# A change to a kernel

A Trainium2 kernel in raw Bass. Each change is traced through the code before it is run; then its result is given, and at the end why.

## The inputs

From the reference program:

~~~python
D_MODEL = 1024
BATCH = 1
SEQ = 256
DEPTH = 2
HEAD_DIM = 64
EPS = 1e-6
N_BRANCH = 3
CONV_WIDTH = D_MODEL
CONV_KERNEL = 31
RET_HEADS = 4
RET_QK_DIM = D_MODEL // RET_HEADS
RET_V_DIM = 2 * RET_QK_DIM
RET_CHUNK = 128
RET_THETA = 10000.0
ATTN_HEADS = D_MODEL // HEAD_DIM
ATTN_KV_HEADS = 4
ATTN_WINDOW = 128
ATTN_BLOCK = 128
ROPE_THETA = 500000.0
ROPE_DIM = HEAD_DIM // 4
IN_SPLITS = (
    2 * CONV_WIDTH,
    CONV_WIDTH,
    RET_HEADS * RET_QK_DIM,
    RET_HEADS * RET_QK_DIM,
    RET_HEADS * RET_V_DIM,
    RET_HEADS * RET_V_DIM,
    ATTN_HEADS * HEAD_DIM,
    ATTN_KV_HEADS * HEAD_DIM,
    ATTN_KV_HEADS * HEAD_DIM,
    ATTN_HEADS * HEAD_DIM,
    N_BRANCH * D_MODEL,
)
IN_WIDTH = sum(IN_SPLITS)
D_MIX = D_MODEL
N_Q_HEADS = 8
N_KV_HEADS = 2
GQA_GROUP = N_Q_HEADS // N_KV_HEADS
D_ATTN = N_Q_HEADS * HEAD_DIM
D_KV = N_KV_HEADS * HEAD_DIM
WINDOW = 128
ATT_BLOCK = 128
N_BUCKETS = 32
MAX_DISTANCE = 128
D_CONV = D_MIX // 4
CONV_WIDTH_2 = 3
def setup_inputs(seed=0):
    out = dict(first_inputs(seed))
    for name, value in second_inputs(seed + 1).items():
        if name != "x":
            out[name + "_2"] = value
    return out
def setup_inputs(seed=0):
    import zlib
    import numpy as np
    out = dict(_drawn_inputs(seed))
    spreads = {}
    factors = {'conv_b': 4.766,
     'conv_ln_g': 7.603,
     'conv_ln_b': 8.0,
     'q_norm_g': 8.0,
     'k_norm_g': 8.0,
     'attn_sink': 8.0,
     'norm1_g_2': 6.029,
     'norm2_g_2': 8.0,
     'q_norm_g_2': 8.0,
     'k_norm_g_2': 8.0,
     'attn_sink_2': 22.073,
     'sgu_b_2': 8.0,
     'out_norm_g_2': 6.944}
    for name, (base, spread) in spreads.items():
        noise = np.random.default_rng([zlib.crc32(name.encode()), seed]).standard_normal(out[name].shape)
        drawn = base * np.exp(spread * noise) if base else spread * noise
        out[name] = __import__('jax').numpy.asarray(drawn.astype(out[name].dtype))
    for name, factor in factors.items():
        out[name] = (out[name] * factor).astype(out[name].dtype)
    return out
~~~

## The kernel

This version passes the check below. Parts that the changes do not touch are left out, as marked.

~~~python
import numpy as np
from contextlib import ExitStack
import concourse.bass as bass
from concourse import mybir
F32 = mybir.dt.float32
F32R = mybir.dt.float32r
U32 = mybir.dt.uint32
ACT = mybir.ActivationFunctionType
ALU = mybir.AluOpType
AX = mybir.AxisListType
P = 128
DEPTH = 2
# ... lines 13 to 123 left out
class Steps:
# ... lines 125 to 130 left out
    def wait(self, n=None):
        self.engine.wait_ge(self.sem, self.n if n is None else n)
# ... lines 133 to 135 left out
def arena(nc, base):
    at = [base]
    def place(name, shape, dtype=F32, offset=None):
# ... lines 139 to 141 left out
        if offset is None:
# ... lines 143 to 149 left out
CONSTS = dict(ident=128, cosr=256, sinr=256, mask=512, pos=512, neg=512, cosa=16, sina=16, iota=128, caus=128)
# ... lines 151 to 165 left out
def first_layer(nc, env, l, inp):
# ... lines 167 to 170 left out
    n1 = COFF["iota"][0]
# ... lines 172 to 217 left out
    with ExitStack() as cx:
        psA = cx.enter_context(nc.psum_tensor("f_psA", [P, 4, CH], F32))
        psS = cx.enter_context(nc.psum_tensor("f_psS", [P, 4, CH], F32))
        names = """in_x in_par in_bg raw0 raw1 hi_ready lo_ready unit_done acc_read small_ready small_read
            dve_step pool_step const_ready par_ready x_sq x_rstd x_norm h_hi_ready tanh_ready g_t
# ... lines 223 to 225 left out
        S = {n: cx.enter_context(nc.semaphore("f_" + n)) for n in names}
# ... lines 227 to 249 left out
        with nc.Block() as block:
# ... lines 251 to 271 left out
            def _(pe):
# ... lines 273 to 292 left out
                for s in steps:
# ... lines 294 to 307 left out
                    elif kind == "A":
# ... lines 309 to 317 left out
                        for v in range(s["nu"]):
# ... lines 319 to 322 left out
                            for t in range(NT):
                                for k in range(4):
                                    kt = (4 * v + k) % KT
                                    ts_ = slice(t * P, (t + 1) * P)
# ... lines 327 to 359 left out
                    elif name == "attn_start":
                        def scores(p):
                            if p:
                                pe.wait_ge(S["s_masked"], p)
                            for hh in range(2):
                                r = slice(64 * hh, 64 * hh + 64)
# ... lines 366 to 435 left out
            def _(act):
                converted = [0]
                def heads(upto):
                    while converted[0] <= min(upto, U1 - 1):
# ... lines 440 to 443 left out
                        nc.scalar.activation(w_hi[:, u % NW, :], raw[:, u % NRAW, :], ACT.Copy).then_inc(S["hi_ready"], 1)
                        converted[0] += 1
                def half_tanh(n):
# ... lines 447 to 449 left out
                    nc.scalar.activation(tmp[:, q % 4, :], psA[:, n % 4, :], ACT.Tanh, scale=0.5).then_inc(S["tanh_ready"], 1)
                def cast_heads(first, dst, banks):
                    for b in range(banks):
                        act.wait_ge(S["small_ready"], first + b + 1)
                        nc.scalar.activation(dst[:, 2 * b:2 * b + 2, :], psS[:, (first + b) % 4, :].rearrange("p (a n) -> p a n", a=2),
                                             ACT.Copy, scale=0.5).then_inc(S["act_hi"], 1)
# ... lines 456 to 461 left out
                for kt in range(KT):
                    act.wait_ge(S["small_ready"], small["norm"] + kt // 2 + 1)
                    nc.scalar.activation(h_hi[:, kt, :], psS[:, (small["norm"] + kt // 2) % 4, (kt % 2) * T:(kt % 2 + 1) * T],
                                         ACT.Copy, scale=par["norm_g"][:, kt:kt + 1]).then_inc(S["h_hi_ready"], 1)
                asq = 0
                for s in steps:
# ... lines 468 to 487 left out
                    elif name in ("g0", "g1", "g2"):
                        for t in range(NT):
                            act.wait_ge(S["acc_read"], n + t + 1)
                            g = tg[:, t, j * CH:(j + 1) * CH]
                            nc.scalar.activation(g, g, ACT.Tanh, scale=0.5).then_inc(S["g_t"], 1)
# ... lines 493 to 497 left out
                    elif name == "conv_scale":
# ... lines 499 to 501 left out
                        nc.scalar.activation(tmpx8, cy[:, :, :], ACT.Tanh, scale=0.5).then_inc(S["conv_t"], 1)
                        act.wait_ge(S["conv_p"], 1)
                        nc.scalar.activation(a_hi[:, :, :], cy[:, :, :], ACT.Copy, scale=0.25).then_inc(S["act_hi"], 1)
                    elif name in ("tq", "tk"):
                        m = small[f"tq{j}" if name == "tq" else "tk"]
                        dst = qT if name == "tq" else kT
                        for b in range(2):
# ... lines 509 to 511 left out
                            nc.scalar.activation(dst[:, k:k + 2, :].rearrange("p a n -> p (a n)"), psS[:, (m + b) % 4, :], ACT.Copy).then_inc(S["small_read"], 1)
                    elif name == "rv":
                        act.wait_ge(S["unit_done"], s["u"] + s["nu"])
                        act.wait_ge(S["act_lo"], 1)
                        for t in range(NT):
                            act.wait_ge(S["acc_read"], n + t)
                            nc.scalar.activation(rv[:, t, j * CH:(j + 1) * CH], psA[:, (n + t) % 4, :], ACT.Copy).then_inc(S["acc_read"], 1)
                    elif name == "attn_start":
                        def exps(p):
                            act.wait_ge(S["s_negmax"], p + 1)
                            for i in range(4):
                                row = sm[:, p % 2, i * T:(i + 1) * T]
                                c = 4 * p + i
                                ins = nc.scalar.activation(row, row, ACT.Exp, bias=NMX[:, c:c + 1], accum_out=SUM[:, c:c + 1])
# ... lines 526 to 532 left out
                    elif name == "attn_probs":
# ... lines 534 to 536 left out
                        for hh in range(2):
                            nc.scalar.activation(pt[:, hh, :], psS[:, 2 + hh, :], ACT.Copy).then_inc(S["pt_read"], 1)
# ... lines 539 to 555 left out
            def _(pool):
                own = Steps(pool, S["pool_step"])
                def rstd(dst, src, width, scale, done):
                    own.link(nc.gpsimd.tensor_scalar(dst, src, scale, EPS, ALU.mult, ALU.add))
# ... lines 560 to 568 left out
                def modulation(u):
# ... lines 570 to 575 left out
                    by_c = env["c_act"][:, :].rearrange("p (k n) -> p k n", n=1).to_broadcast([P, KT, 256])
# ... lines 577 to 595 left out
            def _(dve):
                own = Steps(dve, S["dve_step"])
# ... lines 598 to 654 left out
                bc8 = lambda ap: ap.rearrange("p (o n) -> p o n", o=1).to_broadcast([P, KT, T])
                def rotate_heads(x, t, heads_):
                    cos = con["cosa"][:, 8 * t:8 * t + 8].rearrange("p (a b n) -> p a b n", a=1, b=1).to_broadcast([P, heads_, 2, 8])
                    sin = con["sina"][:, 8 * t:8 * t + 8].rearrange("p (a b n) -> p a b n", a=1, b=1).to_broadcast([P, heads_, 2, 8])
# ... lines 659 to 667 left out
                for s in steps:
# ... lines 669 to 689 left out
                    elif name in ("aq", "akv"):
# ... lines 691 to 696 left out
                        for t in range(NT):
                            i = asq - NT + t
                            gain = (par["qg"] if nh == 8 else par["kg"]).rearrange("p (h n) -> p h n", h=1).to_broadcast([P, nh, 64])
# ... lines 700 to 706 left out
                            r = ARS[:, 8 * i:8 * i + nh].rearrange("p (h n) -> p h n", n=1).to_broadcast([P, nh, 64])
# ... lines 708 to 716 left out
                    elif name in ("rq", "rk"):
                        dst = rqT if name == "rq" else rkT
                        cos = con["cosr"].rearrange("p (a n) -> p a n", a=1).to_broadcast([P, 2, T])
                        sin = con["sinr"].rearrange("p (a n) -> p a n", a=1).to_broadcast([P, 2, T])
# ... lines 721 to 774 left out
                    elif name == "attn_start":
                        def masked(p):
# ... lines 777 to 779 left out
                            mask = con["mask"].rearrange("p (a n) -> p a n", a=1).to_broadcast([P, 2, CH])
# ... lines 781 to 785 left out
                            ns = NSINK[:, 2 * p:2 * p + 2].rearrange("p (h t) -> p h t", t=1).to_broadcast([P, 2, NT])
# ... lines 787 to 791 left out
                    elif name == "attn_values":
                        c = slice(4 * j, 4 * j + 4)
# ... lines 794 to 868 left out
NE = 128
# ... lines 870 to 896 left out
def prepare(nc, env, inp):
# ... lines 898 to 904 left out
    with ExitStack() as cx:
        psb = cx.enter_context(nc.psum_tensor("p_psb", [P, H2, CH], F32))
        names = "in_c in_rel x_copied c_tanh_ready c_sum c_ready neg_row bias_mm bias_rows bias_out".split()
        S = {n: cx.enter_context(nc.semaphore("p_" + n)) for n in names}
        with nc.Block() as block:
# ... lines 910 to 916 left out
            def _(act):
                act.dma_start(c_in[:, :], inp["c"]).then_inc(S["in_c"], 16)
                act.wait_ge(S["in_c"], 16)
                nc.scalar.activation(c_tanh[:, :], c_in[:, :], ACT.Tanh, scale=0.5).then_inc(S["c_tanh_ready"], 1)
# ... lines 921 to 927 left out
            def _(pe):
                pe.wait_ge(S["in_rel"], 32)
                pe.wait_ge(S["neg_row"], 1)
                for h in range(H2):
                    last = nc.tensor.matmul(psb[:, h, 0:BIAS_N], rel[0:33, h:h + 1].to_broadcast([33, P]), pick[0:33, :], start=True, stop=True)
# ... lines 933 to 944 left out
def second_mixer(nc, env, l, inp):
# ... lines 946 to 950 left out
    iota = pb("s_iota", [P, P])
# ... lines 952 to 994 left out
    with ExitStack() as cx:
        psA = cx.enter_context(nc.psum_tensor("s_psA", [P, 4, CH], F32))
        psS = cx.enter_context(nc.psum_tensor("s_psS", [P, 4, CH], F32))
        names = """in_x in_par in_bias raw0 raw1 hi_ready lo_ready unit_done acc_read small_ready small_read
            dve_step pool_step const_ready in_parts0 in_parts1 in_parts2 in_parts3 mod_mm mod_here x_sq x_rstd x_norm h_hi_ready h_lo_ready a_sq a_ss a_rstd a_qn
# ... lines 1000 to 1002 left out
        S = {n: cx.enter_context(nc.semaphore("s_" + n)) for n in names}
# ... lines 1004 to 1012 left out
        with nc.Block() as block:
            @block.sync
            def _(sp):
                sp.dma_start(Xr[:, :, :], x_dram).then_inc(S["in_x"], 16)
                n1 = COFF["iota"][0]
# ... lines 1018 to 1022 left out
                sp.dma_start(iota[:, :], inp["consts"][:, n1:n1 + P]).then_inc(S["in_par"], 16)
# ... lines 1024 to 1041 left out
            def _(pe):
# ... lines 1043 to 1046 left out
                def two_tiles(m, tile, ready=None):
# ... lines 1048 to 1063 left out
                for s in steps:
# ... lines 1065 to 1098 left out
                    elif name == "mix":
# ... lines 1100 to 1118 left out
                        def scores(p):
                            if p:
                                pe.wait_ge(S["s_masked"], 2 * p)
                            for hh in range(2):
                                r = slice(64 * hh, 64 * hh + 64)
# ... lines 1124 to 1127 left out
                        for p in range(4):
# ... lines 1129 to 1140 left out
                            v = slice((p // 2) * 64, (p // 2) * 64 + 64)
# ... lines 1142 to 1149 left out
                        for c in range(KT):
                            last = nc.tensor.matmul(psS[:, c // 4, (c % 4) * P:(c % 4 + 1) * P], G1[:, c:c + 1].to_broadcast([P, P]), ident[:, :],
# ... lines 1152 to 1164 left out
            def _(act):
                converted = [0]
                def heads(upto):
                    while converted[0] <= min(upto, U2 - 1):
# ... lines 1169 to 1172 left out
                        nc.scalar.activation(w_hi[:, u % NW, :], raw[:, u % NRAW, :], ACT.Copy).then_inc(S["hi_ready"], 1)
                        converted[0] += 1
                def h_heads(first, gain, shift):
                    for kt in range(KT):
                        act.wait_ge(S["small_ready"], first + kt // 2 + 1)
                        nc.scalar.activation(h_hi[:, kt, :], psS[:, (first + kt // 2) % 4, (kt % 2) * T:(kt % 2 + 1) * T], ACT.Identity,
                                             scale=gain[:, kt:kt + 1], bias=shift[:, kt:kt + 1]).then_inc(S["h_hi_ready"], 1)
# ... lines 1180 to 1187 left out
                for s in steps:
# ... lines 1189 to 1197 left out
                    elif name == "mix":
# ... lines 1199 to 1204 left out
                        def exps(p):
                            act.wait_ge(S["s_negmax"], p + 1)
                            for t in range(NT):
                                for hh in range(2):
                                    row = sm[:, p % 2, hh * 384:hh * 384 + P] if t == 0 else sm[:, p % 2, hh * 384 + P:hh * 384 + 384]
                                    c = 4 * p + 2 * t + hh
                                    ins = nc.scalar.activation(row, row, ACT.Exp, bias=NMX[:, c:c + 1], accum_out=SUM[:, c:c + 1])
                            ins.then_inc(S["s_exp"], 1)
                            for hh in range(2):
                                c = slice(4 * p + hh, 4 * p + hh + 3, 2)
# ... lines 1215 to 1217 left out
                        for p in range(4):
# ... lines 1219 to 1223 left out
                            for hh in range(2):
                                nc.scalar.activation(pt[:, hh, :], psS[:, 2 + hh, 0:384], ACT.Copy).then_inc(S["pt_read"], 1)
                        act.wait_ge(S["c_n"], 1)
                        for k in range(2):
                            nc.scalar.activation(a_hi[:, 4 + k, :], cy[:, k, :], ACT.Copy, scale=par["gain"][:, 4 + k:5 + k]).then_inc(S["a_hi_ready"], 1)
# ... lines 1229 to 1234 left out
                        for i in range(3):
                            act.wait_ge(S["small_ready"], small["tm"] + i + 1)
                            for kk in range(2):
                                kt = (0, 2, 6)[i] + kk
                                nc.scalar.activation(a_hi[:, kt, :], psS[:, (small["tm"] + i) % 4, kk * T:(kk + 1) * T], ACT.Copy,
                                                     scale=par["gain"][:, kt:kt + 1]).then_inc(S["a_hi_ready"], 1)
# ... lines 1241 to 1247 left out
            def _(pool):
                own = Steps(pool, S["pool_step"])
                def rstd(dst, src, width, scale, done):
                    own.link(nc.gpsimd.tensor_scalar(dst, src, scale, EPS, ALU.mult, ALU.add))
# ... lines 1252 to 1272 left out
            def _(dve):
                own = Steps(dve, S["dve_step"])
# ... lines 1275 to 1313 left out
                V.tensor_tensor(sgw[:, :, :], sgw[:, :, :], caus[:, :].rearrange("p (a n) -> p a n", a=1).to_broadcast([P, 4, P]),
# ... lines 1315 to 1317 left out
                for s in steps:
# ... lines 1319 to 1323 left out
                    if name in ("q", "kvsu"):
# ... lines 1325 to 1331 left out
                        for t in range(NT):
                            i = i0 + t
                            gain = (par["qg"] if nh == 8 else par["kg"]).rearrange("p (h n) -> p h n", h=1).to_broadcast([P, nh, 64])
# ... lines 1335 to 1342 left out
                            r = ARS[:, at[i]:at[i] + nh].rearrange("p (h n) -> p h n", n=1).to_broadcast([P, nh, 64])
# ... lines 1344 to 1351 left out
                    elif name == "sv":
# ... lines 1353 to 1355 left out
                        V.tensor_tensor(sv[:, :, :].rearrange("p t (g n) -> p (t g) n", n=64), x,
                                        GSS.rearrange("p (g n) -> p g n", n=1).to_broadcast([P, 8, 64]), ALU.subtract).then_inc(S["acc_read"], 1)
# ... lines 1358 to 1377 left out
                    elif name == "mix":
# ... lines 1379 to 1389 left out
                        V.tensor_tensor(x, x, GRS.rearrange("p (g n) -> p g n", n=1).to_broadcast([P, 8, 64]), ALU.mult).then_inc(S["g_vn"], 1)
                        dve.wait_ge(S["c_sd"], 1)
                        own.link(V.reciprocal(rt[:, :], rt[:, :]))
                        V.tensor_tensor(cy[:, :, :], cy[:, :, :], rt[:, :].rearrange("p (a n) -> p a n", a=1).to_broadcast([P, 2, T]), ALU.mult).then_inc(S["c_n"], 1)
                        dve.wait_ge(S["g_mm"], 1)
                        mixed = psA[:, n_gate % 4, :].rearrange("p (t n) -> p t n", t=NT)
                        for g in range(4):
                            c = slice(g * 64, (g + 1) * 64)
                            ins = V.scalar_tensor_tensor(ys[:, :, c], mixed[:, :, c], par["sgu_b"][:, g:g + 1], su[:, :, c], ALU.add, ALU.mult)
                            ins.then_inc(S["acc_read"], 1) if g == 3 else own.step(ins)
                        def masked(p):
# ... lines 1401 to 1409 left out
                            own.link(V.tensor_reduce(nm[:, 2:4], s2[:, :, P:384], AX.X, ALU.max, negate=True))
                            nm2 = nm.rearrange("p (t h) -> p t h", t=NT)
                            ns = NSINK[:, 2 * p:2 * p + 2].rearrange("p (t h) -> p t h", t=1).to_broadcast([P, NT, 2])
                            V.tensor_tensor(nm2, nm2, ns, ALU.min).then_inc(S["s_negmax"], 1)
                        masked(0)
                        for p in range(4):
                            if p < 3:
                                masked(p + 1)
                            c = slice(4 * p, 4 * p + 4)
                            dve.wait_ge(S["s_sink"], p + 1)
                            own.link(V.tensor_tensor(RDEN[:, c], SUM[:, c], ES[:, c], ALU.add))
                            own.link(V.reciprocal(RDEN[:, c], RDEN[:, c]))
                            dve.wait_ge(S["o_ready"], p + 1)
                            o = psA[:, (n_heads + p) % 4, 0:256].rearrange("p (t h n) -> p t h n", t=NT, h=2)
                            r = RDEN[:, c].rearrange("p (t h n) -> p t h n", t=NT, n=1).to_broadcast([P, NT, 2, 64])
                            V.tensor_tensor(ya[:, :, 2 * p * 64:(2 * p + 2) * 64].rearrange("p t (h n) -> p t h n", h=2), o, r,
                                            ALU.mult).then_inc(S["acc_read"], 1)
                        dve.wait_ge(S["g1_mm"], 1)
                        dve.wait_ge(S["x_sq"], 2)
                        V.tensor_copy(g1[:, :].rearrange("p (a n) -> p a n", a=2), psS[:, 0:2, :]).then_inc(S["g1_ready"], 1)
                        for k in range(2):
                            dve.wait_ge(S["a_hi_ready"], k + 1)
                            ins = V.scalar_tensor_tensor(a_lo[:, 4 + k, :], cy[:, k, :], par["gain"][:, 4 + k:5 + k], a_hi[:, 4 + k, :].bitcast(F32),
                                                         ALU.mult, ALU.subtract)
                            ins.then_inc(S["c_n"], 1) if k else own.step(ins)
                        for half, (y, c) in enumerate(((ys, 2), (ya, 0))):
                            dve.wait_ge(S["y_rstd"], half + 1)
                            for t in range(NT):
                                V.tensor_scalar(y[:, t, :], y[:, t, :], YRS[:, c + t:c + t + 1], None, ALU.mult).then_inc(S["y_n"], 1)
                        for i in range(3):
                            dve.wait_ge(S["a_hi_ready"], 4 + 2 * i)
                            for kk in range(2):
                                kt = (0, 2, 6)[i] + kk
                                ins = V.scalar_tensor_tensor(a_lo[:, kt, :], psS[:, (small["tm"] + i) % 4, kk * T:(kk + 1) * T], par["gain"][:, kt:kt + 1],
                                                             a_hi[:, kt, :].bitcast(F32), ALU.mult, ALU.subtract)
                                ins.then_inc(S["small_read"], 1) if kk else own.step(ins)
                    elif name == "out":
                        for t in range(NT):
                            c = slice(j * CH, (j + 1) * CH)
                            w = tmp[:, 2 * j + t, :]
                            V.tensor_tensor(w, A[t], g1[:, c], ALU.mult).then_inc(S["acc_read"], 1)
                            dve.wait_ge(S["acc_read"], n + t + 1)
                            V.tensor_tensor(Xr[:, t, c], Xr[:, t, c], w, ALU.add).then_inc(S["x_done"], 1)
                    elif name == "norm2":
                        dve.wait_ge(S["x_rstd"], 2)
                        x_norm(RS2)
                        h_rests(small["norm2"], GS2, SH2, KT)
        clear(nc, S)
PQ = 16
ND = PQ + NE
NU = ND + NE
FIRST = 56
STAGED = 11
GROUP = 4
# ... lines 1464 to 1470 stand in the diff
def peer(nc, env, l, inp):
    x_dram = env["xd"]
    pb = arena(nc, env["base"])
    h_hi, h_lo, mod = env["h_hi"], env["h_lo"], env["mod"]
    i1T, i2T, gT = (pb("e_" + n, [P, T]) for n in ("i1T", "i2T", "gT"))
    ident = pb("e_ident", [P, P])
    iota = pb("e_iota", [P, P])
    raw = pb("e_raw", [P, RING, D])
    hi = pb("e_hi", [P, RING, D], F32R)
    lo = pb("e_lo", [P, RING, D], F32R)
    B = pb("e_b", [P, STAGED, T])
    hot_at = pb.at[0]
    hot1 = pb("e_hot1", [P, HOTS, GROUP, NE])
    hot2 = pb("e_hot2", [P, HOTS, GROUP, NE])
    A_at = pb.at[0]
    A = pb("e_a", [P, NE, T])
    assert pb.at[0] <= nc.sbuf_usable_end, (pb.at[0], nc.sbuf_usable_end)
    gact = pb("e_gact", [P, 2, T], offset=hot_at)
    g_hi = pb("e_ghi", [P, 2, T], F32R, offset=hot_at + 2048)
    g_lo = pb("e_glo", [P, 2, T], F32R, offset=hot_at + 4096)
    Xr = pb("e_x", [P, NT, D], offset=A_at)
    prod = pb("e_prod", [P, NT, D], offset=A_at + 8192)
    gate = pb("e_gate", [P, D], offset=A_at + 16384)
    late = arena(nc, A_at + FIRST * T * 4)
    keys = late("e_keys", [P, 16, NE])
    qp = late("e_qp", [P, 2, 2, T])
    sc = late("e_sc", [P, 8, 4, NE])
    sc2 = late("e_sc2", [P, 4, NE])
    tv = late("e_tv", [P, 2, NT, 8, 16])
    ti = late("e_ti", [P, 2, NT, 8, 16], U32)
    tf = late("e_tf", [P, 2, NT, 8, 16])
    cand = late("e_cand", [P, NT, 256])
    cand2 = late("e_cand2", [P, NT, 256])
    bv = late("e_bv", [P, NT, 8, 16])
    bp = late("e_bp", [P, NT, 8, 16], U32)
    bx = late("e_bx", [P, 2, NT, 8, 16], U32)
    bf = late("e_bf", [P, 2, NT, 8, 16])
    hots = late("e_hots", [P, 4, 16, 16])
    iv = late("e_iv", [P, 3, NT, P])
    esum = late("e_esum", [P, 16])
    assert late.at[0] <= A_at + NE * T * 4
# ... lines 1512 to 1518 stand in the diff
        psD = lambda n: ps[:, n % 4, 0:T]
        psS = lambda i: ps[:, 4 + i % 2, :]
        psW = lambda g: ps[:, 4 + g % 4, :].rearrange("p (k n) -> p n k", k=GROUP)
        psY = lambda t, c: ps[:, 4 + 2 * t + c, :]
        def lo_wait(engine, i):
            if i < BY_POOL:
                engine.wait_ge(S["lo_pool"], i + 1)
            else:
                engine.wait_ge(S["lo_dve"], i + 1 - BY_POOL)
        with nc.Block() as block:
            @block.sync
            def _(sp):
                n1 = COFF["iota"][0]
                def load(i):
                    if i < ND:
                        src = inp["down"][bass.ds(l * ND + i, 1), :, :]
                    else:
                        src = inp["up"][bass.ds(l * NE + (i - ND), 1), :, :]
                    if i >= RING:
                        lo_wait(sp, i - RING)
                    sp.dma_start(raw[:, i % RING, :], src.rearrange("o p n -> p (o n)")).then_inc(raw_in[i % RING], 16)
                for i in range(RING):
                    load(i)
                sp.dma_start(keys[:, :, :].rearrange("p g t -> p (g t)"), inp["keys"][bass.ds(l, 1), :, :].rearrange("o p n -> p (o n)")).then_inc(S["in_keys"], 16)
                sp.dma_start(ident[:, :], inp["consts"][:, 0:P]).then_inc(S["in_const"], 16)
                sp.dma_start(iota[:, :], inp["consts"][:, n1:n1 + P]).then_inc(S["in_const"], 16)
                for i in range(RING, NU):
                    load(i)
                    if i == ND + 64:
                        sp.wait_ge(S["g_lo_ready"], 32)
                        sp.dma_start(Xr[:, :, :], x_dram).then_inc(S["in_x"], 16)
                sp.wait_ge(S["x_done"], 4)
                sp.dma_start(x_dram, Xr[:, :, :]).then_inc(S["out_x"], 16)
                sp.wait_ge(S["out_x"], 16)
            @block.gpsimd
            def _(pool):
                for i in range(BY_POOL):
# ... lines 1556 to 1561 stand in the diff
                    lo_wait(pe, n)
                    if n >= 4:
                        pe.wait_ge(S["psd_read"], n - 3)
                    r = n % RING
                    for kt in range(KT):
                        c = slice(kt * P, (kt + 1) * P)
                        for i, (w, h) in enumerate(fp32_pieces(hi[:, r, c], lo[:, r, c], h_hi[:, kt, :], h_lo[:, kt, :])):
                            last = nc.tensor.matmul(psD(n), w, h, start=kt == 0 and i == 0, stop=kt == KT - 1 and i == 2)
                    last.then_inc(S["unit_done"], 1)
                def scores(h):
                    pe.wait_ge(S["psd_read"], 2 * h + 2)
                    if h >= 2:
                        pe.wait_ge(S["sc_copied"], h - 1)
                    for t in range(NT):
                        for k in range(2):
                            last = nc.tensor.matmul(psS(h)[:, (2 * t + k) * NE:(2 * t + k + 1) * NE], qp[:, h % 2, k, t * P:(t + 1) * P],
# ... lines 1578 to 1584 stand in the diff
                    for k in range(GROUP):
                        last = nc.tensor.matmul(ps[:, 4 + g % 4, k * NE:(k + 1) * NE], hot2[:, g % HOTS, k, :], hot1[:, g % HOTS, k, :],
                                                start=True, stop=True)
                    last.then_inc(S["w_mm"], 1)
                def up(x):
                    lo_wait(pe, ND + x)
                    pe.wait_ge(S["g_lo_ready"], x + 1)
                    b, r = x % 2, (ND + x) % RING
                    for t in range(NT):
                        tok = slice(t * P, (t + 1) * P)
                        for i, g, w in ((0, g_hi, hi), (1, g_hi, lo), (2, g_lo, hi)):
                            for c in range(2):
                                last = nc.tensor.matmul(psY(t, c), g[:, b, tok], w[:, r, c * CH:(c + 1) * CH],
                                                        start=x == 0 and i == 0, stop=x == NE - 1 and i == 2)
                    last.then_inc(S["unit_done"], 1)
                down(0)
                down(1)
                pe.wait_ge(S["in_keys"], 16)
                for h in range(1, 8):
                    down(2 * h)
                    down(2 * h + 1)
                    scores(h - 1)
                down(PQ)
                scores(7)
                for n in range(PQ + 1, PQ + FIRST):
                    down(n)
                pe.wait_ge(S["in_const"], 32)
                pe.wait_ge(S["sc_copied"], 8)
                pe.wait_ge(S["iv_ready"], 1)
                for i in range(3):
                    for t in range(NT):
                        last = nc.tensor.transpose(ps[:, 4 + i, t * P:(t + 1) * P], iv[:, i, t, :], ident[:, :])
                    last.then_inc(S["picks_mm"], 1)
                for g in range(GROUPS):
                    gates(g)
                    n = staged_after(g)
                    if n is not None:
                        down(n)
                for n in range(PQ + FIRST + STAGED, ND):
                    down(n)
                pe.wait_ge(S["psd_read"], ND)
                for c in range(KT):
                    last = nc.tensor.matmul(ps[:, c // 4, (c % 4) * P:(c % 4 + 1) * P], mod[:, 40 + c:41 + c].to_broadcast([P, P]), ident[:, :],
                                            start=True, stop=True)
                last.then_inc(S["gate_mm"], 1)
                pe.wait_ge(S["w_read_act"], GROUPS)
                for x in range(NE):
                    up(x)
            @block.scalar
            def _(act):
                def head(i):
                    act.wait_ge(raw_in[i % RING], 16 * (i // RING + 1))
                    if i >= RING:
                        act.wait_ge(S["unit_done"], i - RING + 1)
                    nc.scalar.activation(hi[:, i % RING, :], raw[:, i % RING, :], ACT.Copy).then_inc(S["hi_ready"], 1)
                def take(n):
                    act.wait_ge(S["unit_done"], n + 1)
                    x = n - PQ
                    if x < 0:
                        h, k = divmod(n, 2)
                        if h >= 2 and k == 0:
                            act.wait_ge(S["score_mm"], h - 1)
                        ins = nc.scalar.activation(qp[:, h % 2, k, :], psD(n), ACT.Copy)
                    elif x < FIRST:
                        ins = nc.scalar.activation(A[:, x, :], psD(n), ACT.Gelu)
                    elif x < FIRST + STAGED:
                        ins = nc.scalar.activation(B[:, x - FIRST, :], psD(n), ACT.Gelu)
                    else:
                        w = x - FIRST - STAGED
                        if w >= 2:
                            act.wait_ge(S["weighted"], w - 1)
                        ins = nc.scalar.activation(gact[:, w % 2, :], psD(n), ACT.Gelu)
                    ins.then_inc(S["psd_read"], 1)
# ... lines 1658 to 1669 stand in the diff
                def weighted_head(x):
                    if x >= 2:
                        act.wait_ge(S["unit_done"], ND + x - 1)
                    if x < FIRST:
                        act.wait_ge(S["w_read_dve"], GROUPS)
                    elif x < FIRST + STAGED:
                        act.wait_ge(S["staged_mult"], 1)
                    else:
                        act.wait_ge(S["weighted"], x - FIRST - STAGED + 1)
                    nc.scalar.activation(g_hi[:, x % 2, :], A[:, x, :], ACT.Copy).then_inc(S["g_hi_ready"], 1)
                for i in range(RING):
                    head(i)
                for n in range(PQ + FIRST):
                    if n == PQ + FIRST - 4:
                        act.wait_ge(S["t_sub"], 1)
                        nc.scalar.activation(iv[:, 2, :, :], iv[:, 2, :, :], ACT.Exp).then_inc(S["t_exp"], 1)
                    take(n)
# ... lines 1687 to 1696 stand in the diff
                        take(n)
                        head(n + RING)
                n = staged_after(GROUPS - 1)
                take(n)
                head(n + RING)
                for n in range(PQ + FIRST + STAGED, ND):
                    take(n)
                    head(n + RING)
                    if n == ND - 2:
                        weighted_head(0)
                weighted_head(1)
                for x in range(NE):
                    if x + 2 < NE:
                        weighted_head(x + 2)
                    if x + RING < NE:
                        head(ND + x + RING)
                    if x == 40:
                        act.wait_ge(S["gate_mm"], 1)
                        act.wait_ge(S["g_lo_ready"], 32)
                        nc.scalar.activation(gate[:, :].rearrange("p (a n) -> p a n", a=2), ps[:, 0:2, :], ACT.Copy).then_inc(S["gate_ready"], 1)
            @block.vector
            def _(dve):
                own = Steps(dve, S["dve_step"])
                V = nc.vector
                kt4 = lambda x: x.rearrange("p k t s -> p (k t) s")
                def choose(h):
                    dve.wait_ge(S["sc_copied"], h + 1)
                    rows = [(t, k) for t in range(NT) for k in range(2)]
                    for t, k in rows:
                        own.step(V.max(tv[:, k, t, h, 0:8], sc[:, h, 2 * t + k, :]))
                    own.wait()
                    for t, k in rows:
                        own.step(V.match_replace(sc2[:, 2 * t + k, :], tv[:, k, t, h, 0:8], sc[:, h, 2 * t + k, :], -3.0e38))
                    for t, k in rows:
                        own.step(V.max_index(ti[:, k, t, h, 0:8], tv[:, k, t, h, 0:8], sc[:, h, 2 * t + k, :]))
                    own.wait(own.n - 4)
                    for t, k in rows:
                        own.step(V.max(tv[:, k, t, h, 8:16], sc2[:, 2 * t + k, :]))
                    own.wait()
                    for t in range(NT):
                        first = tv[:, 0, t, h, :].rearrange("p (a c) -> p a c", c=1).to_broadcast([P, 16, 16])
                        second = tv[:, 1, t, h, :].rearrange("p (a c) -> p a c", a=1).to_broadcast([P, 16, 16])
                        own.step(V.tensor_tensor(cand[:, t, :].rearrange("p (a c) -> p a c", a=16), first, second, ALU.add))
                    for t, k in rows:
                        own.step(V.max_index(ti[:, k, t, h, 8:16], tv[:, k, t, h, 8:16], sc2[:, 2 * t + k, :]))
                    own.wait(own.n - 4)
                    for t in range(NT):
                        own.step(V.max(bv[:, t, h, 0:8], cand[:, t, :]))
                    own.wait()
                    for t in range(NT):
                        own.step(V.match_replace(cand2[:, t, :], bv[:, t, h, 0:8], cand[:, t, :], -3.0e38))
                    for t in range(NT):
                        own.step(V.max_index(bp[:, t, h, 0:8], bv[:, t, h, 0:8], cand[:, t, :]))
                    own.wait(own.n - 2)
                    for t in range(NT):
                        own.step(V.max(bv[:, t, h, 8:16], cand2[:, t, :]))
                    own.wait()
                    for t in range(NT):
                        own.step(V.max_index(bp[:, t, h, 8:16], bv[:, t, h, 8:16], cand2[:, t, :]))
                    own.wait()
                def key_numbers(h):
                    own.step(V.tensor_scalar(bx[:, 0, :, h, :], bp[:, :, h, :], 4, None, ALU.logical_shift_right))
                    own.step(V.tensor_scalar(bx[:, 1, :, h, :], bp[:, :, h, :], 15, None, ALU.bitwise_and))
                    own.step(V.tensor_copy(kt4(tf[:, :, :, h, :]), kt4(ti[:, :, :, h, :])))
                    own.wait(own.n - 1)
                    own.link(V.tensor_copy(kt4(bf[:, :, :, h, :]), kt4(bx[:, :, :, h, :])))
                    which = kt4(bf[:, :, :, h, :]).rearrange("p q (s c) -> p q s c", c=1).to_broadcast([P, 4, 16, 16])
                    places = iota[:, 0:16].rearrange("p (q s c) -> p q s c", q=1, s=1).to_broadcast([P, 4, 16, 16])
                    own.link(V.tensor_tensor(hots[:, :, :, :], which, places, ALU.is_equal))
# ... lines 1766 to 1779 stand in the diff
                    V.tensor_tensor(a, psW(g)[:, 0:FIRST, :], a, ALU.mult).then_inc(S["w_read_dve"], 1)
                def rest(i):
                    if BY_POOL <= i < NU:
                        dve.wait_ge(S["hi_ready"], i + 1)
                        V.tensor_tensor(lo[:, i % RING, :], raw[:, i % RING, :], hi[:, i % RING, :].bitcast(F32), ALU.subtract).then_inc(S["lo_dve"], 1)
                def weigh(n):
                    x = n - PQ
                    dve.wait_ge(S["psd_read"], n + 1)
                    V.tensor_tensor(A[:, x, :], A[:, x, :], gact[:, (x - FIRST - STAGED) % 2, :], ALU.mult).then_inc(S["weighted"], 1)
                def weighted_rest(x):
                    dve.wait_ge(S["g_hi_ready"], x + 1)
                    V.tensor_tensor(g_lo[:, x % 2, :], A[:, x, :], g_hi[:, x % 2, :].bitcast(F32), ALU.subtract).then_inc(S["g_lo_ready"], 1)
                dve.wait_ge(S["in_const"], 32)
                for h in range(8):
                    choose(h)
                    key_numbers(h)
                own.wait()
                best = bv[:, :, :, :].rearrange("p t h s -> p (t h) s")
                e = iv[:, 2, :, :].rearrange("p t (h s) -> p (t h) s", s=16)
                V.tensor_tensor(e, best, best[:, :, 0:1].to_broadcast([P, 16, 16]), ALU.subtract).then_inc(S["t_sub"], 1)
                dve.wait_ge(S["t_exp"], 1)
                own.link(V.tensor_reduce(esum[:, :], e, AX.X, ALU.add))
                own.link(V.reciprocal(esum[:, :], esum[:, :]))
                V.tensor_tensor(e, e, esum[:, :].rearrange("p (a c) -> p a c", c=1).to_broadcast([P, 16, 16]), ALU.mult).then_inc(S["iv_ready"], 1)
                for i, dst in enumerate((i1T, i2T, gT)):
                    dve.wait_ge(S["picks_mm"], i + 1)
                    V.tensor_copy(dst[:, :], ps[:, 4 + i, 0:T]).then_inc(S["picks_copied"], 1)
# ... lines 1807 to 1817 stand in the diff
                a = A[:, FIRST:FIRST + STAGED, :]
                V.tensor_tensor(a, a, B[:, :, :], ALU.mult).then_inc(S["staged_mult"], 1)
                for n in range(first, ND):
                    weigh(n)
                    rest(n + RING)
                    if n == ND - 1:
                        weighted_rest(0)
                weighted_rest(1)
                for x in range(NE):
                    if x + 2 < NE:
                        weighted_rest(x + 2)
                    rest(ND + x + RING)
                dve.wait_ge(S["gate_ready"], 1)
                dve.wait_ge(S["unit_done"], NU)
                dve.wait_ge(S["in_x"], 16)
                for n in range(4):
                    t, c = divmod(n, 2)
                    cols = slice(c * CH, (c + 1) * CH)
                    V.tensor_tensor(prod[:, t, cols], psY(t, c), gate[:, cols], ALU.mult).then_inc(S["prod_done"], 1)
                for n in range(4):
                    t, c = divmod(n, 2)
                    cols = slice(c * CH, (c + 1) * CH)
                    dve.wait_ge(S["prod_done"], n + 1)
                    V.tensor_tensor(Xr[:, t, cols], Xr[:, t, cols], prod[:, t, cols], ALU.add).then_inc(S["x_done"], 1)
        clear(nc, S)
def program(nc, inp):
    env = dict(xd=inp["out"], bias_rows=inp["bias_rows"])
    persistent(nc, env)
    prepare(nc, env, inp)
    with nc.Fori(0, DEPTH) as l:
        first_layer(nc, env, l, inp)
    with nc.Fori(0, DEPTH) as l:
        second_mixer(nc, env, l, inp)
        peer(nc, env, l, inp)
def unit_array(w, r0, c0, layout):
    tiles, cols = (4, 512) if layout == "A" else (8, 256)
    cut = w[r0:r0 + tiles * P, c0:c0 + cols]
    return cut.reshape(tiles, P, cols).transpose(1, 0, 2).reshape(P, UNIT)
def columns(v):
    return v.reshape(-1, P).T
def constants():
    f = np.float32
    pos = np.arange(T, dtype=f)
    def angles(theta, half):
        inv = f(theta) ** (-np.arange(half, dtype=f) / f(half))
        return (pos[:, None] * inv[None, :].astype(f)).astype(f)
    ar = angles(10000.0, 128)
    aa = angles(500000.0, 8)
    i, j = np.arange(T)[None, :], np.arange(T)[:, None]
    qi, kj = np.arange(T)[:, None], np.arange(T)[None, :]
    token_rows = lambda a: a.reshape(NT, P, -1).transpose(1, 0, 2).reshape(P, -1)
    parts = dict(
        ident=np.eye(P), cosr=np.cos(ar).T, sinr=np.sin(ar).T,
        mask=token_rows(np.where(np.abs(qi - kj) <= 128, 0.0, NEG)),
        pos=token_rows(np.maximum(i - j, 0)), neg=token_rows(np.maximum(j - i, 0)),
        cosa=token_rows(np.cos(aa)), sina=token_rows(np.sin(aa)),
        iota=np.tile(np.arange(P), (P, 1)), caus=np.triu(np.ones((P, P))))
# ... lines 1875 to 1894 left out
def second_arrays(c_2, rel_bias_2, w_ada_2, b_ada_2, norm1_g_2, norm2_g_2, w_in_2, q_norm_g_2, k_norm_g_2, attn_sink_2,
# ... lines 1896 to 1921 left out
    return dict(c=np.ascontiguousarray(columns(c_2[0])),
                rel=rel_bias_2, pick=pick, ada=ada, par2=par, ws2=ws2,
                sgw=np.ascontiguousarray(sgu_w_2.transpose(0, 3, 1, 2).reshape(DEPTH, P, 4 * P)),
                keys=np.ascontiguousarray(peer_sub_keys_2.transpose(0, 4, 1, 2, 3).reshape(DEPTH, P, 16 * NE)),
                down=np.concatenate([peer_wq_2.reshape(DEPTH, KT, P, PQ, P).transpose(0, 3, 2, 1, 4).reshape(DEPTH, PQ, P, D),
                                     peer_down_2.reshape(DEPTH, NE, NE, KT, P).transpose(0, 1, 4, 3, 2).reshape(DEPTH, NE, P, D)],
                                    axis=1).reshape(DEPTH * ND, P, D),
                up=peer_up_2.reshape(DEPTH * NE, NE, D))
# ... lines 1930 to 1949 left out
~~~

## The check

Each version is built for the chip and then run in the instruction-level simulator with its race detector on. The run must end, and the outputs must be finite and agree with the reference within bounds. A version can fail by a data race, a semaphore race, a deadlock, NaN or inf, wrong values, a read of memory that it has not written, or a refusal by the build. The simulator fills memory that was never written with NaN and refuses most reads of bytes that still belong to an earlier tile. The race detector takes semaphore waits and drains, with what follows from them, as order. Queue order serves between TensorE's matmuls and transposes, except in the row-tile case below; on another engine it does not order a compute instruction's write after an earlier compute instruction's read, whatever the distance. It also counts as data races, when nothing orders them, two engines on one PSUM bank and 32-partition quadrant, reads included; two matmuls from different row tiles of one tiling mode into one bank and quadrant; and two Pool instructions in which different Q7 cores both read or both write the same 16 partitions, the cores being counted from each operand's start partition. A wait on an engine's compute instruction covers its earlier compute instructions. Most reads of SBUF or PSUM bytes last written under another tensor's name are refused, padding included.

## Change 1, to the kernel above

~~~diff
--- before.py
+++ after.py
@@ -1464,7 +1464,7 @@
 GROUPS = T // GROUP
 HOTS = 3
 RING = 3
-BY_POOL = PQ + FIRST + STAGED + RING
+BY_POOL = PQ + FIRST + RING
 def staged_after(g):
     n = (g + 1) * STAGED // GROUPS
     return PQ + FIRST + n - 1 if n > g * STAGED // GROUPS else None
@@ -1512,7 +1512,7 @@
     with ExitStack() as cx:
         ps = cx.enter_context(nc.psum_tensor("e_ps", [P, 8, CH], F32))
         names = """in_const in_keys raw0 raw1 raw2 in_x out_x hi_ready lo_pool lo_dve unit_done psd_read score_mm sc_copied
-            dve_step t_sub t_exp iv_ready picks_mm picks_copied hot1_ready hot2_ready gated w_mm w_read_dve w_read_act
+            dve_step t_sub t_exp iv_ready picks_mm picks_copied hot1_ready hot2_ready w_mm w_read_dve w_read_act
             staged_mult weighted g_hi_ready g_lo_ready gate_mm gate_ready prod_done x_done""".split()
         S = {n: cx.enter_context(nc.semaphore("e_" + n)) for n in names}
         raw_in = [S["raw0"], S["raw1"], S["raw2"]]
@@ -1556,6 +1556,15 @@
                     pool.wait_ge(S["hi_ready"], i + 1)
                     nc.gpsimd.tensor_tensor(lo[:, i % RING, :], raw[:, i % RING, :], hi[:, i % RING, :].bitcast(F32),
                                             ALU.subtract).then_inc(S["lo_pool"], 1)
+                pool.wait_ge(S["in_const"], 32)
+                pool.wait_ge(S["picks_copied"], 2)
+                for g in range(GROUPS):
+                    if g >= HOTS:
+                        pool.wait_ge(S["w_mm"], g - HOTS + 1)
+                    for k in range(GROUP):
+                        t = g * GROUP + k
+                        ins = nc.gpsimd.tensor_scalar(hot2[:, g % HOTS, k, :], iota[:, :], i2T[:, t:t + 1], None, ALU.is_equal)
+                    ins.then_inc(S["hot2_ready"], 1)
             @block.tensor
             def _(pe):
                 def down(n):
@@ -1578,7 +1587,7 @@
                                                     keys[:, 2 * h + k, :], start=True, stop=True)
                     last.then_inc(S["score_mm"], 1)
                 def gates(g):
-                    pe.wait_ge(S["gated"], g + 1)
+                    pe.wait_ge(S["hot1_ready"], g + 1)
                     pe.wait_ge(S["hot2_ready"], g + 1)
                     if g >= 4:
                         pe.wait_ge(S["w_read_act"], g - 3)
@@ -1658,12 +1667,6 @@
                 def scores_out(h):
                     act.wait_ge(S["score_mm"], h + 1)
                     nc.scalar.activation(sc[:, h, :, :].rearrange("p a n -> p (a n)"), psS(h), ACT.Copy).then_inc(S["sc_copied"], 1)
-                def gated(g):
-                    act.wait_ge(S["hot1_ready"], g + 1)
-                    for k in range(GROUP):
-                        row = hot1[:, g % HOTS, k, :]
-                        ins = nc.scalar.activation(row, row, ACT.Copy, scale=gT[:, g * GROUP + k:g * GROUP + k + 1])
-                    ins.then_inc(S["gated"], 1)
                 def to_a(g):
                     act.wait_ge(S["w_read_dve"], g + 1)
                     nc.scalar.activation(A[:, FIRST:NE, g * GROUP:(g + 1) * GROUP], psW(g)[:, FIRST:NE, :], ACT.Copy).then_inc(S["w_read_act"], 1)
@@ -1687,10 +1690,7 @@
                     if 3 <= n <= PQ and (n % 2 or n == PQ):
                         scores_out(n // 2 - 1)
                     head(n + RING)
-                gated(0)
                 for g in range(GROUPS):
-                    if g + 1 < GROUPS:
-                        gated(g + 1)
                     to_a(g)
                     n = staged_after(g - 1) if g else None
                     if n is not None:
@@ -1766,14 +1766,13 @@
                     num = kt4(tf[:, :, :, h, :]).rearrange("p q (s c) -> p q s c", s=1).to_broadcast([P, 4, 16, 16])
                     own.link(V.tensor_tensor(hots[:, :, :, :], hots[:, :, :, :], num, ALU.mult))
                     own.step(V.tensor_reduce(iv[:, 0:2, :, h * 16:(h + 1) * 16].rearrange("p k t s -> p (k t) s"), hots[:, :, :, :], AX.X, ALU.add))
-                def one_hots(g):
+                def gated(g):
                     if g >= HOTS:
                         dve.wait_ge(S["w_mm"], g - HOTS + 1)
-                    tokens = slice(g * GROUP, (g + 1) * GROUP)
-                    for hot, picks, ready in ((hot1, i1T, "hot1_ready"), (hot2, i2T, "hot2_ready")):
-                        V.tensor_tensor(hot[:, g % HOTS, :, :], iota[:, :].rearrange("p (a n) -> p a n", a=1).to_broadcast([P, GROUP, NE]),
-                                        picks[:, tokens].rearrange("p (a n) -> p a n", n=1).to_broadcast([P, GROUP, NE]),
-                                        ALU.is_equal).then_inc(S[ready], 1)
+                    for k in range(GROUP):
+                        t = g * GROUP + k
+                        ins = V.tensor_scalar(hot1[:, g % HOTS, k, :], iota[:, :], i1T[:, t:t + 1], gT[:, t:t + 1], ALU.is_equal, ALU.mult)
+                    ins.then_inc(S["hot1_ready"], 1)
                 def into_a(g):
                     dve.wait_ge(S["w_mm"], g + 1)
                     a = A[:, 0:FIRST, g * GROUP:(g + 1) * GROUP]
@@ -1807,11 +1806,18 @@
                 dve.wait_ge(S["picks_copied"], 3)
                 dve.wait_ge(S["psd_read"], PQ + FIRST)
                 for g in range(GROUPS):
-                    one_hots(g)
+                    gated(g)
                     if g >= 2:
                         into_a(g - 2)
+                    n = staged_after(g - 4) if g >= 4 else None
+                    if n is not None:
+                        rest(n + RING)
                 into_a(GROUPS - 2)
                 into_a(GROUPS - 1)
+                for g in range(GROUPS - 4, GROUPS):
+                    n = staged_after(g)
+                    if n is not None:
+                        rest(n + RING)
                 dve.wait_ge(S["w_read_act"], GROUPS)
                 first = PQ + FIRST + STAGED
                 dve.wait_ge(S["psd_read"], first)
~~~

### Trace

**Step 1: the hunks.**
- `BY_POOL` goes from `PQ + FIRST + STAGED + RING` = 16+56+11+3 = 86 to 75. It feeds `lo_wait`, the Pool loop and `rest`.
- The semaphore `gated` leaves `names`.
- Pool gains a loop of 64 groups × 4 `tensor_scalar` into `hot2[:, g % HOTS, k, :]`, reading `iota` and `i2T`, with waits on `in_const`, `picks_copied`, `w_mm`, and increments of `hot2_ready`.
- PE `gates` waits on `hot1_ready` instead of `gated`.
- ScalarE loses `gated`, its in-place scaling of `hot1`, and the calls to it.
- VectorE's `one_hots` becomes `gated`: four `tensor_scalar` into `hot1`, with scalars from `i1T` and `gT`.
- VectorE's group loop calls `rest(n + RING)` for `staged_after(g - 4)`, and a tail loop covers g = 60..63.

**Step 2: does the new `lo` split cover every unit once, in order?** `staged_after(g)` yields 72..82 at g = 5, 11, 17, 23, 29, 34, 40, 46, 52, 58, 63 (for g = 5, 66//64 = 1 and 55//64 = 0; for g = 63, 704//64 = 11). So `rest` is called for 75..85. In the loop g - 4 reaches 59, which covers the first ten. The tail finds only 63 and calls `rest(85)`. Afterwards `first` = 83 and `rest(n + RING)` starts at 86. With `BY_POOL <= i < NU`, the `lo_dve` increments come for 75, 76, ..., 271, and `i + 1 - BY_POOL` gives 1 for 75 and 12 for 86. Pool does 0..74, and `lo_pool` reaches 75, the highest value waited for. No unit is missed or doubled.

**Step 3: is the ring safe when VectorE writes `lo[75 % 3]`?** Slot 0 was written by Pool for unit 72 and read by `down(72)`. `rest(75)` waits `hi_ready` 76. That comes from `head(75)`, which waits `unit_done` 73, so PE has finished unit 72, and PE itself waited `lo_pool` 73 before reading. Pool's write, PE's reads and the new write are chained. `load(78)` overwrites `raw` slot 0 after `lo_wait(sp, 75)`, that is `lo_dve` 1, so VectorE's read is over; ScalarE's read precedes it through `hi_ready`. `head(78)` writes `hi` slot 0 after `unit_done` 76, and `down(75)` had waited `lo_dve` 1, which covers VectorE's read of `hi`. Every access on this ring has its wait.

**Step 4: can VectorE's early `rest` block the loop?** At g = 9, `rest(75)` needs `head(75)`. ScalarE issues it in its iteration 6, after `to_a(6)` and `take(72)`. `to_a(6)` needs `w_read_dve` 7, from `into_a(6)`, which VectorE issued at its iteration 8. `take(72)` needs `down(72)`, queued after `gates(5)`, with `lo_pool` 73 and `psd_read` 69, both available.
- In general a unit staged at s is headed after `to_a(s+1)`, which needs `into_a(s+1)`, done at VectorE iteration s+3; `rest` is at s+4.
- Middle trip, s = 23: `down(75)` waits `lo_dve` 1, produced at VectorE iteration 9. `rest(78)` is at iteration 27, and `load(78)` has waited only on `lo_dve` 1.
- Last trip, s = 63: `head(85)` follows `to_a(63)`, which needs `into_a(63)`, and that is issued before the tail loop. `take(82)` needs `down(82)`, which waits `lo_dve` 8, from `rest(82)` at iteration 50.

The lag of four leaves a whole iteration to spare.

**Step 5: does the group pipeline itself cycle with Pool in it?** Pool finishes `lo` 74 after `head(74)`, which ScalarE issues at n = 71, before any group work. `in_const` is loaded before the ring proceeds, and `picks_copied` 2 comes from VectorE copies that depend on PE transposes, not on `hot2`. At g = 3 Pool waits `w_mm` 1, VectorE the same for `hot1`. `gates(0)` needs `hot1_ready` 1 and `hot2_ready` 1. `gates(4)` needs `w_read_act` 1, so `to_a(0)`, so `into_a(0)`, issued at VectorE iteration 2. At g = 63 both producers wait `w_mm` 61, and `gates(60)` needs `w_read_act` 57, besides `hot1_ready` 61 and `hot2_ready` 61. Dependencies always point to earlier groups.

**Step 6: are the new Pool reads and writes ordered?** `i2T` is the second of three VectorE copies, each incrementing `picks_copied` in queue order with a wait between, so 2 means `i1T` and `i2T` are written. The third increment cannot stand in for the second. `iota` arrives under `in_const` 32 and is only read afterwards. `hot2` slot g % 3 was read by `gates(g-3)`, closed by `w_mm` g-2. `hot2_ready` sits on the fourth instruction; the check states that a wait on an engine's compute instruction covers its earlier compute instructions. All operands start at partition 0, so each Q7 core keeps to its own 16 partitions, the case where the Trainium skill's GPSIMD warning about cores running apart does not bite. Everything is SBUF, as that engine requires.

**Step 7: is `hot1` still right and ordered?** The old value was (iota == i1T), then times `gT` on ScalarE. `ALU.is_equal, ALU.mult` with two fp32 `[P, 1]` scalars gives the same product. The skill's vector page requires two pointer scalars to share a dtype, which holds: `i1T` and `gT` are both F32. `dve.wait_ge(S["picks_copied"], 3)` precedes the reads, so same-engine read-after-write has its semaphore. The overwrite of slot g % 3 waits `w_mm`.

**Step 8: what did the removed ScalarE block order?** Its `hot1_ready` wait also held back `to_a(0)`, whose A region overlays `keys`, `iv`, `sc` and the rest of `late`. `to_a(0)` still waits `w_read_dve` 1; that VectorE instruction waited `w_mm` 1, so PE's transposes and VectorE's selection are over. Pool touches nothing in `late`. `gact`, `g_hi` and `g_lo` overlay exactly `hot1`'s 6144 bytes: `take(83)` writes `gact` after `unit_done` 84, and `down(83)` follows `gates(63)`, which followed all `hot1` writes. `hot2` lies beyond that overlay.

**Step 9: PSUM.** `gates(0..2)` overwrite transposes in banks 4..6. `hot1_ready` 1 is incremented by VectorE after its `picks_copied` 3 wait, so those bank reads have completed. From g = 4 `w_read_act` g-3 guards reuse, and ScalarE reads a bank only after VectorE. No new engine reaches PSUM.

**Step 10: build matters.** `gated` as a semaphore has no remaining use in the printed lines. Pool's `tensor_scalar` is already called in the kernel with immediates; the form with a pointer scalar and `None` appears on VectorE. The Trainium skill does not say that Pool refuses a pointer scalar or `is_equal`; this remains a small residual risk.

**Step 11: weighing.** No fault was found. The riskiest new access is VectorE's write of `lo` for units 75..85 inside the group loop; `act.wait_ge(S["unit_done"], i - RING + 1)` behind `hi_ready` closes it. The forecast is a pass.

Verdict before the run: it passes the check (chance of passing: 90 in 100).

### Result

The version passed the check. It also gave the right result on a Trainium2 chip.

## Why change 1 passed

A near version deadlocked:

~~~text
DeadlockException: Deadlock detected!
simulate(): machine quiescent with 31 timeline(s) still parked — deadlock:
  core 0 I-11557: parked on SemWait { wait: SyncWait { sync_type: semaphore, id: 239, ant_name: Some("e_hot1_ready"), wait_mode: sem_ge_imm, wait_value: Some(9), wait_reg: None }, receive_overhead_ns: 12 }
  core 0 I-16000: parked on SemWait { wait: SyncWait { sync_type: semaphore, id: 242, ant_name: Some("e_w_read_dve"), wait_mode: sem_ge_imm, wait_value: Some(7), wait_reg: None }, receive_overhead_ns: 8 }
[cut]
~~~

From that version to this one:

~~~diff
--- before.py
+++ after.py
@@ -1810,10 +1810,10 @@
                     if g >= 2:
                         into_a(g - 2)
-                    n = staged_after(g - 2) if g >= 2 else None
+                    n = staged_after(g - 4) if g >= 4 else None
                     if n is not None:
                         rest(n + RING)
                 into_a(GROUPS - 2)
                 into_a(GROUPS - 1)
-                for g in (GROUPS - 2, GROUPS - 1):
+                for g in range(GROUPS - 4, GROUPS):
                     n = staged_after(g)
                     if n is not None:
~~~

The change moves the `lo` of units 75 to 84 into VectorE's group loop and that of unit 85 into the short loop after it, so VectorE now waits there on ScalarE's `head`, while ScalarE waits on VectorE's `into_a`. `rest(75)` waits `dve.wait_ge(S["hi_ready"], i + 1)`, value 76. `head(75)` supplies it in ScalarE's iteration 6, behind `to_a(6)`, which needs `w_read_dve` 7 from `into_a(6)`. VectorE issues `into_a(6)` at iteration 8.

The line that keeps this right is `n = staged_after(g - 4) if g >= 4 else None`: since `staged_after(5)` is 72, `rest(75)` falls at iteration 9, after `into_a(6)`.

The near version used `g - 2`, so `rest(75)` came at iteration 7, before `into_a(6)`. By then `gated(0)` to `gated(7)` had run, so `e_hot1_ready` stopped at 8. The message shows one timeline parked on value 9, which is the wait of `gates(8)`, and another on `e_w_read_dve` 7, which is the wait of `to_a(6)`. VectorE's own wait is in the cut part; that it is `hi_ready` 76 follows from the code. The deciding rule comes from the code: each engine's stream stops at an unmet wait, so the producer must stand earlier in the stream.

The trace in hindsight. The forecast was right. Step 4 decided it: it names the wait between `rest(75)` and `into_a(6)` and places them at iterations 9 and 8. Its formula, `into_a(s+1)` at s+3 and `rest` at s+4, also yields the near version's failure: a lag of two puts `rest` at s+2, before its producer. Step 11 is loose in one point: it puts unit 85 inside the group loop, while `rest(85)` stands in the tail loop, as Step 2 says. The eleven values of `staged_after`, the `lo_dve` values 1, 8 and 12, the `w_mm` value 61 and the 6144 bytes of `hot1` all hold.

Step 10 left open whether Pool takes `is_equal` with a pointer scalar; the passing build and the correct chip run settle that for this form.

To carry over. When work that waits on a second engine is moved into a loop which that engine also waits on, write down the iteration at which each wait and its producer are issued, and check that the producer stands earlier in the waiting engine's own stream.
